# A change to a kernel

A Trainium2 kernel in Tile. Each change is traced through the code before it is run; then its result is given, and at the end why.

## The inputs

From the reference program:

~~~python
D_MODEL = 1024
BATCH = 1
SEQ = 512
DEPTH = 1
N_MEM = 256
D_MIX = D_MODEL
HEAD_DIM = 64
RET_WIDTH = D_MIX // 2
RWKV_WIDTH = D_MIX - RET_WIDTH
RET_HEADS = RET_WIDTH // HEAD_DIM
RWKV_HEADS = RWKV_WIDTH // HEAD_DIM
RET_CHUNK = 128
ROPE_BASE = 10000.0
DECAY_LORA = 64
AAA_LORA = 64
GATE_LORA = 160
RET_PROJ = 4 * RET_WIDTH
RWKV_PROJ = 3 * RWKV_WIDTH + DECAY_LORA + AAA_LORA + GATE_LORA
D_IN_PROJ = RET_PROJ + RWKV_PROJ
XATTN_HEADS = 4
XATTN_HEAD_DIM = D_MODEL // XATTN_HEADS
D_FF = 4 * D_MODEL
RMS_EPS = 1e-6
GN_EPS_RET = 1e-5
GN_EPS_RWKV = 64e-5
N_MIXERS = 4
N_HEADS_TOTAL = D_MODEL // HEAD_DIM
HPM = N_HEADS_TOTAL // N_MIXERS
GW = HPM * HEAD_DIM
MIX_WIDTH = GW * N_MIXERS
DIFF_QK_DIM = HEAD_DIM // 2
D_FF_2 = 2816
CONV_WIDTH = 3
NUM_BUCKETS = 32
MAX_EXACT = NUM_BUCKETS // 2
MAX_DISTANCE = 128
N_BIAS_HEADS = 2 * HPM
Q_BLOCK = 128
CMP_LEN = 32
CMP_STRIDE = 16
SEL_LEN = 64
N_SEL = 16
WINDOW = 512
FORCED_SCORE = 1.0e4
NEG = -1.0e30
EPS = 1e-6
def setup_inputs(seed=0):
    out = dict(first_inputs(seed))
    for name, value in second_inputs(seed + 1).items():
        if name != "x":
            out[name + "_2"] = value
    return out
def setup_inputs(seed=0):
    import zlib
    import numpy as np
    out = dict(_drawn_inputs(seed))
    spreads = {}
    factors = {'ret_gn_w': 2.909,
     'ret_gn_b': 6.914,
     'rwkv_w_up': 8.0,
     'rwkv_a0': 3.73,
     'rwkv_a_up': 3.728,
     'rwkv_k_k': 3.344,
     'rwkv_k_a': 2.977,
     'rwkv_gn_w': 3.242,
     'rwkv_gn_b': 8.0,
     'norm_xattn': 8.0,
     'norm_mem': 7.541,
     'norm_mix_g_2': 8.0,
     'norm_ffn_g_2': 8.0,
     'diff_qnorm_g_2': 8.0,
     'diff_knorm_g_2': 8.0,
     'diff_lambda_2': 24.256,
     'diff_subln_g_2': 41.865,
     'fox_qnorm_g_2': 8.0,
     'fox_knorm_g_2': 8.0,
     'fox_b_f_2': 36.571,
     'nsa_qnorm_g_2': 8.0,
     'nsa_knorm_g_2': 8.0,
     'ffn_conv_b_2': 23.691,
     'nsa_pe_2': 3.518}
    for name, (base, spread) in spreads.items():
        noise = np.random.default_rng([zlib.crc32(name.encode()), seed]).standard_normal(out[name].shape)
        drawn = base * np.exp(spread * noise) if base else spread * noise
        out[name] = __import__('jax').numpy.asarray(drawn.astype(out[name].dtype))
    for name, factor in factors.items():
        out[name] = (out[name] * factor).astype(out[name].dtype)
    return out
~~~

## The kernel

This version passes the check below. Parts that the changes do not touch are left out, as marked.

~~~python
import itertools
import math
from contextlib import ExitStack
import numpy as np
import concourse.bass as bass
import concourse.tile as tile
from concourse import mybir
F32 = mybir.dt.float32
F32R = mybir.dt.float32r
I32 = mybir.dt.int32
AF = mybir.ActivationFunctionType
OP = mybir.AluOpType
# ... lines 13 to 15 left out
S = 512
D = 1024
NT = 4
KT = 8
MEM = 256
FF = 4096
FF2 = 2816
EPS = 1e-6
# ... lines 24 to 31 stand in the diff
ADB = 2
ADQ = "scalar"
HOLD = (("mm", "mm", "mm", "ax"), ("ax", "ax"))
# ... lines 35 to 40 left out
BP = (0, 1, 2, 3)
# ... lines 42 to 60 left out
def _tables(x):
    f = np.float32
    sh = SH_PERM
    half = np.arange(128) // 64
# ... lines 65 to 70 left out
    t0["bones"] = (half[:, None] == half[None]).astype(f)
# ... lines 72 to 137 left out
def _chunk(w, cols, rows=None):
# ... lines 139 to 144 left out
    def add(w, cols, rows=None):
# ... lines 146 to 206 left out
def _pack(d):
    off, parts, o = {}, [], 0
    for n, a in d.items():
        a = np.ascontiguousarray(a)
        off[n] = (o, a.shape[1])
# ... lines 212 to 217 stand in the diff
        pool = lambda n, **k: ctx.enter_context(tc.tile_pool(name=n, **k))
        self.cst = pool("cst", bufs=1)
        self.wp = pool("wp", bufs=2)
        self.dr = pool("dr", bufs=1, space=DRAM)
        self.c = self.p = {}
        self.nc.scalar.preload_act_table_set(SILU)
        self.bias = {}
# ... lines 225 to 230 stand in the diff
        self.nc.scalar.dma_start(t, self.a[f"tab{i}"])
        for name, (o, w) in off.items():
            name = name[:-2] if name.endswith("_2") else name
            self.c[name] = t[:, o:o + w]
    def const(self, v, n=1):
        if v not in self.bias:
            t = self.cst.tile([128, 1], F32, name=f"b{len(self.bias)}")
            self.nc.gpsimd.memset(t, v)
            self.bias[v] = t
        return self.bias[v]
    def psum(self, **bufs):
        self.pbufs = bufs
        return self.tc.tile_pool(name="ps", bufs=1, space=PSUM, reuse_waits="tile")
    def bank(self, tag):
        return self.ps.tile([128, 512], F32, tag=tag, bufs=self.pbufs[tag], name=tag)
# ... lines 246 to 249 left out
    def act(self, out, in_, func=AF.Copy, **k):
        want = SETS.get(func)
        if want is None:
            return self.nc.scalar.activation(out=out, in_=in_, func=func, **k)
        if self.aset not in want:
            self.aset = want[0]
            load = self.nc.scalar.preload_act_table_set(self.aset).ins
            for x in self.aseg:
                self.after(load, x)
            self.aload, self.aseg = load, []
        i = self.nc.scalar.activation(out=out, in_=in_, func=func, **k)
        self.after(i.ins, self.aload)
        self.aseg.append(i.ins)
        return i
    def after(self, ins, first):
        dep = mybir.DependencyInfo(mybir.DependencyClass.NoSync, mybir.DependencyReason.DATA)
# ... lines 266 to 277 stand in the diff
        n = in_.shape[0]
        return self.nc.tensor.transpose(out, in_, self.c["ident"][:n, :n])
    def split(self, hi, lo, src):
        self.act(hi, src)
        self.tt(lo, src, hi.bitcast(F32), OP.subtract)
    def half(self, src, n, i):
        t = self.wp.tile([128, 1024], F32, tag="wraw", bufs=2, name="wraw")[:, :n]
        return t, src[:, i * n:(i + 1) * n]
    def halves(self, src):
        out = []
        for i in range(2):
            t, s = self.half(src, src.shape[1] // 2, i)
            self.nc.sync.dma_start(t, s)
            out.append(t)
        return out
    def fetch(self, nk, ncol, between=None):
        nc = self.nc
        n = nk * ncol
        src = self.a["weights"][self.woff:self.woff + 128 * n].rearrange("(p c) -> p c", p=128)
        self.woff += 128 * n
        hi, lo = [self.wp.tile([128, 2048], F32R, tag=t, name=t)[:, :n] for t in ("whi", "wlo")]
        for i in range(2):
            r, s = self.half(src, n // 2, i)
            for z in range(2 if between else 1):
                m = n // 4 if between else n // 2
# ... lines 303 to 309 stand in the diff
        return nk, ncol, v(hi), v(lo)
    def chunk(self):
        while len(self.wready) < 2 and self.plan:
            self.wready.append(self.fetch(*self.plan.pop(0)))
# ... lines 314 to 318 left out
    def gemm_t(self, acts, evac, n=512, base=0, kmajor=False, ks=None, sh=None, tag="mm", mid=None):
        nk, ncol, hi, lo = self.chunk()
        ah, al = acts
        if ks is not None:
            ah, al = (lambda k: acts[0](ks[k])), (lambda k: acts[1](ks[k]))
        cols = [slice(m * 128, m * 128 + 128) for m in range(ncol // 128)]
        if kmajor:
            bias = [()] * len(cols)
            if sh is not None:
                pool, s2 = sh
                pb = self.axps()[0:2, :ncol]
                for k in range(nk):
                    self.mm(pb, s2[:, k], hi[:, k], k == 0, False)
                    self.mm(pb, s2[:, k], lo[:, k], False, k == nk - 1)
# ... lines 333 to 335 left out
                for m, c in enumerate(cols):
# ... lines 337 to 341 left out
                bias = [(b[:, w + m:w + m + 1],) for m in range(len(cols))]
            tags = [tag] * len(cols) if isinstance(tag, str) else tag
            ps = [self.bank(z)[:, :n] for z in tags]
            for k in range(nk):
                if mid and k == mid[0]:
                    mid[1]()
                for c, o in zip(cols, ps):
                    self.mm3(o, hi[:, k, c], lo[:, k, c], ah(k), al(k), k == 0, k == nk - 1)
            self.flush()
            def drain(fn=evac):
# ... lines 352 to 355 left out
        else:
            drain = None
# ... lines 358 to 364 left out
        if not evac:
            return drain
        if kmajor:
            return drain()
        rest(evac, 0)
    def gemm_n(self, acts, evac, nt=NT, kmajor=False, tag="mm"):
        nk, ncol, hi, lo = self.chunk()
        ah, al = acts
        tok = lambda t: slice(128 * t, 128 * t + 128)
        if kmajor:
# ... lines 375 to 378 left out
            def drain(fn=evac):
                for t, o in enumerate(ps):
                    fn(t, 1, o.unsqueeze(1))
            return drain() if evac else drain
# ... lines 383 to 398 left out
        self.act(y, ms, AF.Ln, bias=self.const(eps))
        self.act(y, y, AF.Exp, scale=-0.5)
# ... lines 401 to 408 left out
    def first_norm(self, GA, p1, pr, xp):
# ... lines 410 to 420 left out
        drain = [self.gemm_n(self.acts_of(raw), None, kmajor=i == 0) for i in range(2)]
# ... lines 422 to 446 left out
        return self.acts_of(raw), tabs, scaled, rc, finish, drain
# ... lines 448 to 493 left out
    def ret_half(self, u, acts, rt, tabs, rc=None, finish=None, drain=None):
# ... lines 495 to 500 left out
        def rope(dst, scale):
            def evac(t0, n, ps):
# ... lines 503 to 508 left out
                for z in range(2):
                    sn = sins[:, t, z].unsqueeze(2).broadcast_to([128, n, 4, 32])
                    src = ps.rearrange("p i (h z e) -> p i h z e", z=2, e=32)[:, :, :, 1 - z]
# ... lines 512 to 527 left out
        if drain:
            drain[0](rope(qN, None))
            drain[1](rope(kN, gk))
# ... lines 531 to 616 left out
    def rwkv(self, acts, GA, p1, pers, rw):
# ... lines 618 to 620 left out
        lo, gl = self.rwkv_lora(acts)
# ... lines 622 to 710 left out
        self.act(Pt, sgw, AF.Exp, scale=-KAPPA, bias=self.const(OFFS))
        Q = sgw[:, :, 1:]
        ch = lambda t: t.rearrange("p (c i) -> p c i", i=64)
        self.act(Q, Q, AF.Exp, scale=KAPPA, bias=self.const(-OFFS))
# ... lines 715 to 717 left out
        self.act(sq, k, AF.Square, scale=p["k_k"][:, col])
# ... lines 719 to 722 left out
        self.act(rn, rn, AF.Ln, scale=2.0 ** 30)
        self.act(rn, rn, AF.Exp, scale=-0.5, bias=self.const(15.0 * math.log(2.0)))
# ... lines 725 to 748 left out
        to = self.pers.tile([128, 8, 32], F32, name=f"to{j}")
# ... lines 750 to 808 left out
    def rwkv_b(self, j):
# ... lines 810 to 812 left out
        src = self.tsc[j].rearrange("u b s t -> (u b) (s t)")
# ... lines 814 to 820 left out
        for s in range(31):
# ... lines 822 to 824 left out
            eng = nc.gpsimd if j in BP else nc.vector
# ... lines 826 to 829 left out
        dst = self.nsc[j].rearrange("u b (c q) t -> q (u b) c t", q=4)
# ... lines 831 to 834 left out
        W, bN, h2, pc, to = st["R"], st["bN"], st["h2"], st["pc"], st["to"]
# ... lines 836 to 925 left out
    def mem_kv(self, GA):
# ... lines 927 to 947 left out
        hh, hl, fh, fl = t[:, 0], t[:, 1], f[:, 0], f[:, 1]
# ... lines 949 to 972 left out
        return tuple(pool.tile([128, KT, S], F32R, tag=tag + z, name=tag + z) for z in "hl")
    def sumsq(self, pool, acc, k, src, scale=None, tag="sq", eng=None):
# ... lines 975 to 982 left out
        self.act(hi, src, AF.Copy, scale=scale)
        self.stt(lo, src, scale, hi.bitcast(F32), OP.mult, OP.subtract)
    def out_proj(self, GB, xp, y, o, X, drain):
# ... lines 986 to 992 left out
        for d in drain:
            d(ev)
        return h, acc
    def xattn(self, GA, GB, GC, xp, qp, X, h, acc):
        nc, c = self.nc, self.c
        kv = tuple(GC.tile([128, 4096], F32R, tag="GC" + z, name="GC" + z) for z in "hl")
        def reload(i):
            for z, raw in enumerate(self.halves(self.kvs[:, 2048 * i:2048 * i + 2048])):
                g = slice(2048 * i + 1024 * z, 2048 * i + 1024 * z + 1024)
                self.split(kv[0][:, g], kv[1][:, g], raw)
# ... lines 1003 to 1006 left out
        def scales():
# ... lines 1008 to 1011 left out
            half = xp.tile([128, NT], F32, name="qhalf")
# ... lines 1013 to 1023 left out
        def scores(hd, q):
            P = qp.tile([128, NT, MEM], F32, tag="xP", bufs=XPB, name="xP")
            for g in range(2):
# ... lines 1027 to 1035 left out
                sm = xp.tile([128, 2], F32, tag="xsm", bufs=2, name="xsm")
# ... lines 1037 to 1082 left out
    def mlp(self, GA, GB, GC, xp, mp, X, h, acc, p2):
# ... lines 1084 to 1087 left out
        s1 = xp.tile([128, S], F32, tag="acc", bufs=2, name="s1")
        s2 = xp.tile([128, S], F32, tag="acc2", name="s2")
# ... lines 1090 to 1119 left out
    def ada_step(self, ap, g, k):
# ... lines 1121 to 1123 left out
        src = self.a["ada"][2048 * 128 * (8 * g + k):2048 * 128 * (8 * g + k + 1)].rearrange("(p c) -> p c", p=128)
# ... lines 1125 to 1153 left out
    def shift_pair(self, pool, i):
        v = pool.tile([128, KT, 2], F32R, name=f"sh{i}")
        m = self.mods(i)
        self.act(v[:, :, 0], m)
        self.tt(v[:, :, 1], m, v[:, :, 0].bitcast(F32), OP.subtract)
        return v
    def second_norm(self, op, s1, s2):
        self.stt(s2, s1, EPS, s2, OP.mult, OP.add)
        q2 = self.axps()
        self.mm(q2, self.c["omean"], s2, True, True)
        return self.nrsqrt(op, q2, EPS * EPS, "comb")
    def final_scale(self, op, s1):
        q1 = self.axps()
        self.mm(q1, self.c["omean"], s1, True, True)
        return self.nrsqrt(op, q1, EPS, "rf"), self.halved(op, self.p["norm_final"], "gfin")
    def adaptive(self, h, X, A, r, sh, tmp):
        for k in range(KT):
            t = tmp[:, k]
            a, s = A[:, k:k + 1], sh[:, k:k + 1]
            self.stt(t, X[:, k], a, r, OP.mult, OP.mult)
            self.act(h[0][:, k], t, AF.Identity, bias=s)
            self.stt(h[1][:, k], t, s, h[0][:, k].bitcast(F32), OP.add, OP.subtract)
# ... lines 1176 to 1178 left out
        ps = self.axps()
# ... lines 1180 to 1184 left out
    def bias_view(self, t, x0, n, step=1):
        return t[:, 511 - x0::-step][:, :n]
    def bias_tile(self, t, h):
# ... lines 1188 to 1194 stand in the diff
        self.act(x, ps)
        self.act(sq, ps, AF.Square)
        def finish():
            ss = self.axps()
            self.mm(ss, c["bmean"] if d == 64 else c["bmean32"], sq, True, True)
# ... lines 1200 to 1205 stand in the diff
            finish()
    def flush(self):
        todo, self.pending = self.pending, []
        for f in todo:
            f()
    def soft_rows(self, pool, maps, fac, own=False):
        nc = self.nc
        nm = len(maps)
# ... lines 1214 to 1222 stand in the diff
                    nc.gpsimd.memset(e[:, n:], 0.0)
                e = e[:, :n]
            elif own:
                e = bias
            else:
                e = pool.tile([128, 512], F32, tag="E", bufs=self.nE, name="E")[:, :n]
            nc.vector.tensor_tensor_reduce(out=e, in0=ps, in1=bias, scale=1.0, scalar=-3.0e38,
                                           op0=OP.add, op1=OP.max, accum_out=mx[:, z:z + 1])
            E.append(e)
        self.ts(mx[:, :nm], mx[:, :nm], -1.0)
        for z in range(nm):
            self.act(E[z], E[z], AF.Exp, bias=mx[:, z:z + 1], accum_out=sm[:, z:z + 1])
        nc.vector.reciprocal(sm[:, :nm], sm[:, :nm])
        for f in fac:
            f(sm)
        return E, sm
    def weighted(self, pool, po, i, items):
        nc = self.nc
        PT = []
        for z, (P, row, v) in enumerate(items):
# ... lines 1243 to 1256 left out
            PT.append(t)
        blk = slice(128 * i, 128 * i + 128)
# ... lines 1259 to 1262 left out
        for z in range(0, len(items), 2):
            grp = list(range(z, min(z + 2, len(items))))
            for j in range(i + 1):
                for y in grp:
# ... lines 1267 to 1272 left out
                    o = po[64 * h:64 * h + 64, blk]
                    if v is None:
# ... lines 1275 to 1281 stand in the diff
        lam_init = 0.8 - 0.6 * math.exp(0.0)
        g = {}
        for z, (n, f) in enumerate((("dq", -0.5 * 32.0 ** -0.5), ("dk", -0.5), ("fq", -0.5 * 0.125), ("fk", -0.5),
                                    ("nq", -0.5 * 0.125), ("nkc", -0.5), ("nsw", -0.5),
# ... lines 1286 to 1299 stand in the diff
                    def early(m, ps, b):
                        self.tt(ts[m], ps, comb, OP.mult)
                        self.ts(ts[m], ts[m], b, scale, OP.add, OP.mult)
                    return drain(early)
                self.gemm_t(acts, ev, kmajor=kmajor, tag="pt" if kmajor else "mm")
            return ts, run
        def v_chunk():
            v = []
            def run():
                v.append(ap.tile([128, NT, 256], F32, tag="v", bufs=2, name="v"))
                self.gemm_n(acts, lambda t, n, ps: self.act(v[0][:, t:t + n], ps))
            return v, run
        def rows(hh, z=None):
            return slice(64 * hh, 64 * hh + 64) if z is None else slice(64 * hh + 32 * z, 64 * hh + 32 * z + 32)
# ... lines 1314 to 1327 stand in the diff
                    x = qa.tile([128, S], F32, tag="qkx", bufs=2, name="qkx")
                    self.act(x, ps)
                    nc.gpsimd.memset(kcx[:, :, :, 31:32], 0.0)
                    for z in range(2):
                        for e in range(2):
                            v = x[rows(z), e:]
                            src = bass.AP(v.tensor, v.offset, [list(v.ap[0]), [2, 16], [16, 31]])
# ... lines 1335 to 1345 stand in the diff
        def rest_chunk():
            dv.append(ap.tile([128, NT, 256], F32, tag="v", bufs=2, name="v"))
            halves = [self.chunk() for _ in range(2)]
            for t in range(NT):
                ps = self.mmps()[:, :400]
                for k in range(KT):
                    _, _, hi, lo = halves[k // 4]
                    tok = slice(128 * t, 128 * t + 128)
                    self.mm3(ps, acts[0](k)[:, tok], acts[1](k)[:, tok], hi[:, k % 4], lo[:, k % 4], k == 0, k == KT - 1)
# ... lines 1355 to 1357 left out
            self.act(gate, rest[:, :, 128:140], AF.Exp, scale=-1.0)
            self.ts(gate, gate, 1.0, None, OP.add)
            nc.vector.reciprocal(gate, gate)
        def bias_set(h0):
            ts = []
            for hd in range(4):
                t = ap.tile([128, 512], F32, tag="bt", bufs=4, name="bt")
                self.bias_tile(t, h0 + hd)
                ts.append(t)
# ... lines 1367 to 1371 left out
        nc.vector.tensor_reduce(lam[:, 0:2], lt, axis=AX.X, op=OP.add)
        self.act(lam[:, 0:2], lam[:, 0:2], AF.Exp)
        self.tt(lam[:, 2:3], lam[:, 1:2], lam[:, 0:1], OP.subtract)
        self.ts(lam[:, 3:4], lam[:, 2:3], lam_init, None, OP.subtract)
# ... lines 1376 to 1378 left out
        kc2 = ap.tile([128, 32], F32, name="kc2")
        vc = ap.tile([32, 64], F32, name="vc")
        self.vc = vc
        def phi_run():
            pc = self.axps()
            for z in range(2):
                for l in range(16):
                    f = 1024 * z + 64 * l
                    self.mm(pc[rows(z), 0:32], phi[:, f:f + 64], kcx[:, z, l], l == 0, l == 15)
# ... lines 1388 to 1394 left out
            for z in range(2):
                self.stt(kc2[rows(z)], kcv[0:64], g["nkc"][0:64], r[0:64], OP.mult, OP.mult)
# ... lines 1397 to 1403 stand in the diff
            for m in range(2):
                st = {}
# ... lines 1406 to 1421 stand in the diff
                                                  sm[:, 0:6].rearrange("p (b h) -> p b h", b=3), gv, OP.mult)]
                        if i == 0:
# ... lines 1424 to 1430 stand in the diff
                            st["po"] = self.bank("po")
                        E = st.pop(i)
                        full = lambda e: bass.AP(e.tensor, e.offset, [list(e.ap[0]), [1, 32]])
                        items = [(full(E[0]), 0, None), (full(E[1]), 1, None),
                                 (E[2], 0, vs), (E[3], 1, vs), (E[4], 0, vw), (E[5], 1, vw)]
                        self.weighted(ap, st["po"], i, items)
# ... lines 1437 to 1443 stand in the diff
            for m in range(2):
                st = {}
# ... lines 1446 to 1455 stand in the diff
                        for hh in range(2):
                            self.ts(E[2 * hh], E[2 * hh], sm[:, 2 * hh:2 * hh + 1])
                            self.stt(E[2 * hh], E[2 * hh + 1], sm[:, 2 * hh + 1:2 * hh + 2], E[2 * hh], OP.mult, OP.add)
                        st[i] = E
                    def s2(m=m, i=i, st=st):
                        if i == 0:
                            st["po"] = self.bank("po")
                        E = st.pop(i)
                        vh = heads_of(dv[0], 0)
                        self.weighted(ap, st["po"], i, [(E[0], 0, vh(2 * m)), (E[2], 1, vh(2 * m + 1))])
                        if i == NT - 1:
                            self.qk_norm(qa, st["po"], 64, g["sub"], [(o[:, m], slice(0, 128))])
                    yield s1, s2
        fq, fq_run = qk_chunk("q", 64, g["fq"])
        fk, fk_run = qk_chunk("k", 64, g["fk"])
        fv, fv_run = v_chunk()
        cq = ap.tile([128, NT, 4], F32, name="fcq")
        cum = ap.tile([4, S], F32, name="fcum")
        def f_setup():
            fl = qa.tile([128, S], F32, tag="qkx", bufs=2, name="fl")[0:4]
# ... lines 1476 to 1478 left out
            self.act(fl, pf[0:4], AF.Identity, bias=p["bf"][0:4])
            fa = qa.tile([128, S], F32, tag="qks", bufs=2, name="fa")[0:4]
            self.act(fa, fl, AF.Abs)
            self.act(fa, fa, AF.Exp, scale=-1.0)
            self.act(fa, fa, AF.Ln, bias=self.const(1.0)[0:4])
            self.stt(fl, fl, 0.0, fa, OP.min, OP.subtract)
# ... lines 1485 to 1489 left out
        def f_units():
            for m in range(2):
                st = {}
                for i in range(NT):
                    def s1(m=m, i=i, st=st):
                        maps = []
                        n = 128 * (i + 1)
                        for hh in range(2):
                            hd = 2 * m + hh
                            if i == 0:
                                pn = self.axps()
                                self.mm(pn, c["nsel"][0:4, 128 * hd:128 * hd + 128], cum, True, True)
                                st["n", hh] = ap.tile([128, S], F32, tag="bt", bufs=4, name="nck")
# ... lines 1503 to 1513 stand in the diff
                            st["po"] = self.bank("po")
                        E = st.pop(i)
                        vh = heads_of(fv[0], 0)
                        self.weighted(ap, st["po"], i, [(E[0], 0, vh(2 * m)), (E[1], 1, vh(2 * m + 1))])
                        if i == NT - 1:
                            self.act(o[:, 2 + m], st["po"])
                    yield s1, s2
        sv, sv_run = v_chunk()
        def s_units():
            for m in range(2):
                st = {}
                for i in range(NT):
                    def s1(m=m, i=i, st=st):
                        n = 128 * (i + 1)
                        E = []
                        for hh in range(2):
                            ps = self.axps()[:, :n]
                            self.mm(ps, sq_[m][rows(hh), 128 * i:128 * i + 128], sk[m][rows(hh), :n], True, True)
                            z = ap.tile([128, 512], F32, tag="E", bufs=self.nE, name="E")[:, :n]
                            self.tt(z, ps, c["negs"][:, 384 - 128 * i:512], OP.add)
                            a = ap.tile([128, 512], F32, tag="E", bufs=self.nE, name="E")[:, :n]
                            self.act(a, z, AF.Abs)
                            self.act(a, a, AF.Exp, scale=-1.0)
                            self.act(a, a, AF.Ln, bias=self.const(1.0))
                            self.stt(a, z, 0.0, a, OP.max, OP.add)
                            nc.vector.tensor_tensor_scan(a[:, ::-1], c["ones"][:, 0:1].broadcast_to([128, n]),
                                                         a[:, ::-1], 0.0, OP.mult, OP.add)
                            self.tt(z, z, a, OP.subtract, nc.gpsimd)
                            self.act(z, z, AF.Exp)
                            E.append(z)
                        st[i] = E
                    def s2(m=m, i=i, st=st):
                        if i == 0:
                            st["po"] = self.bank("po")
                        E = st.pop(i)
                        vh = heads_of(sv[0], 0)
                        self.weighted(ap, st["po"], i, [(E[0], 0, vh(2 * m)), (E[1], 1, vh(2 * m + 1))])
                        if i == NT - 1:
                            self.act(o[:, 4 + m], st["po"])
                    yield s1, s2
# ... lines 1554 to 1560 stand in the diff
        units = itertools.chain(s_units(), n_units(), d_units(), f_units())
        ahead = []
        for u in range(-LA, 32):
# ... lines 1564 to 1569 left out
            if nxt:
                nxt[0]()
                ahead.append(nxt[1])
            self.flush()
            if u >= 0:
# ... lines 1575 to 1580 stand in the diff
        acts = self.acts_of(h)
        gs = []
        for i in range(2):
            z = fp.tile([128, S + 2], F32, name=f"gs{i}")
            nc.gpsimd.memset(z[:, 0:2], 0.0)
            gs.append(z)
        f = 0
        for g, nk in enumerate((8, 8, 6)):
            u = self.pair(GA, "GA") if g % 2 == 0 else self.pair(GC, "GC")
            for i in range(nk):
                st = {}
                def ev(m, ps, b=None):
                    if m == 0:
# ... lines 1594 to 1596 left out
                        else:
                            self.tt(x[:, 2:], ps, r, OP.mult)
                            self.act(x[:, 2:], x[:, 2:], AF.Identity, bias=b)
                        t = fp.tile([128, S], F32, tag="ft", bufs=2, name="ft")
                        self.ts(t, x[:, 0:S], p["cw0"][:, f:f + 1], p["cb"][:, f:f + 1])
                        self.stt(t, x[:, 1:S + 1], p["cw1"][:, f:f + 1], t, OP.mult, OP.add)
                        self.stt(t, x[:, 2:S + 2], p["cw2"][:, f:f + 1], t, OP.mult, OP.add)
                        self.act(t, t, AF.Silu)
                        st["t"] = t
                    else:
# ... lines 1607 to 1609 left out
                        else:
                            v = fp.tile([128, S], F32, tag="ft", bufs=2, name="fv")
                            self.tt(v, ps, r, OP.mult)
                            self.stt(t, v, b, t, OP.add, OP.mult)
                        self.split(u[0][:, i], u[1][:, i], t)
                if f < RAW2:
                    drain[f](ev)
# ... lines 1617 to 1620 left out
            def ev2(m, ps):
                x = X[:, m]
                self.stt(x, ps, gt[:, m:m + 1], x, OP.mult, OP.add)
# ... lines 1624 to 1627 left out
    def run(self, plan, out):
        nc, tc = self.nc, self.tc
        self.plan = list(plan)
        d = lambda n, s: self.dr.tile(s, F32, name=n)
        self.tsc, self.nsc = d("tsc", [4, 8, 4, 32, 32]), d("nsc", [4, 8, 4, 32, 32])
        self.mns = d("mns", [128, KT, MEM])
# ... lines 1634 to 1639 stand in the diff
        pps = ExitStack()
        self.ps = pps.enter_context(self.psum(mm=3, ax=5))
        ga, xs = ExitStack(), ExitStack()
        GA = ga.enter_context(left("GA"))
        with right("p1") as p1:
            with right("pr") as pr:
                with right("xin") as xp, right("ret") as rt:
                    acts, tabs, scaled, rc, finish, drain = self.first_norm(GA, p1, pr, xp)
                    self.hgw = pr.tile([128, 4], F32, name="hgwr")
                    self.ts(self.hgw, self.p["ret_gn_w"], -0.5)
                    acts = self.ret_half(0, acts, rt, scaled, rc, finish, drain)
# ... lines 1651 to 1654 left out
            with right("pers") as pers, right("rw") as rw:
                y, o, drain = self.rwkv(acts, GA, p1, pers, rw)
                self.ada_setup()
            X = xs.enter_context(left("X")).tile([128, KT, S], F32, name="X")
            GB = xs.enter_context(left("GB"))
            xp = xs.enter_context(left("xp"))
            h, acc = self.out_proj(GB, xp, y, o, X, drain)
        gb = ExitStack()
        p2 = gb.enter_context(right("p2"))
        with right("bv") as bp:
            self.bias_tables(bp)
        with right("GC") as GC:
            with right("qp") as qp:
                h, acc = self.xattn(GA, GB, GC, xp, qp, X, h, acc)
            self.load_tables(p2, 3)
# ... lines 1670 to 1677 stand in the diff
        pps = ExitStack()
        self.ps = pps.enter_context(self.psum(mm=2, ax=3, pt=2, po=1))
        sh = (op, self.shift_pair(op, 0))
        h = self.pair(GA, "GA")
        norm = []
        def stats():
            norm.append(self.second_norm(op, s1, s2))
            self.adaptive(h, X, A, norm[0], self.mods(0), tmp)
        drain = self.gemm_t(self.acts_of(raw), None, kmajor=True, sh=sh, mid=(MID2, stats))
        comb, = norm
# ... lines 1688 to 1697 stand in the diff
        order = [0, 1, 4, 5, 6, 7, 2, 3]
        gt = self.mods(2)
        og = []
        with left("at") as ap:
            o = []
            def split_o():
                self.flush()
                og.append(self.pair(GA, "GA"))
                for z, k in enumerate(order[:6]):
                    self.split(og[0][0][:, z], og[0][1][:, z], o[0][:, k])
            def ev(m, ps):
                X = xl[0]
                self.stt(X[:, m], ps, gt[:, m:m + 1], X[:, m], OP.mult, OP.add)
            def partial(i):
                return lambda: self.gemm_t(self.acts_of(og[0]), ev, base=2 * i)
# ... lines 1713 to 1719 stand in the diff
        pps.close()
        og, o, X = og[0], o[0], xl[0]
        for z, k in enumerate(order[6:]):
            self.split(og[0][:, 6 + z], og[1][:, 6 + z], o[:, k])
        with left("GB2") as GB, left("GC2") as GC, right("fp") as fp, self.psum(mm=5, ax=3) as self.ps:
            raw = self.pair(GC, "GC")
            A = fp.tile([128, KT], F32, name="n3A")
            self.ts(A, self.mods(4), -0.5, -0.5)
            self.tt(A, A, self.p["norm_ffn_g"], OP.mult)
            def ev2(m, ps):
                x = X[:, m]
# ... lines 1731 to 1733 left out
            for i in range(2):
                self.gemm_t(self.acts_of(og), ev2, base=4 * i, ks=[6, 7])
# ... lines 1736 to 1738 left out
            def stats():
                ss = self.axps()
                self.mm(ss, self.c["omean"], acc, True, True)
                rs.append(self.nrsqrt(fp, ss, EPS, "r3"))
                tmp = op.tile([128, KT, S], F32, tag="o", name="h3t")
                self.adaptive(h, X, A, rs[0], self.mods(3), tmp)
            if RAW2 == 2:
                drain = [self.gemm_t(self.acts_of(raw), None, kmajor=True, sh=sh)]
                stats()
                drain.append(self.gemm_t(self.acts_of(raw), None, kmajor=True, sh=sh))
            else:
                drain = [self.gemm_t(self.acts_of(raw), None, kmajor=True, sh=sh, mid=(MID, stats))]
            self.ffn2(GA, GC, fp, X, drain, rs[0], h, out)
        gb.close()
        ga.close()
def kernel(**inputs):
# ... lines 1755 to 1770 left out
    phi = x["nsa_phi_w_2"][0].reshape(2, 16, 2, 64, 64).transpose(2, 3, 0, 1, 4)
# ... lines 1772 to 1782 left out
~~~

## The check

Each version is built for the chip and then run in the instruction-level simulator with its race detector on. The run must end, and the outputs must be finite and agree with the reference within bounds. A version can fail by a data race, a semaphore race, a deadlock, NaN or inf, wrong values, a read of memory that it has not written, or a refusal by the build. The simulator fills memory that was never written with NaN and refuses most reads of bytes that still belong to an earlier tile. Tile gives a tile its slot at its first write; tiles of one tag take their slots in the order in which the code first writes them, while other ready work may be reordered; a deadlock over slots is found when the kernel is built.

## Change 1, to the kernel above

~~~diff
--- before.py
+++ after.py
@@ -24,8 +24,18 @@
 LNEXP, SILU, SIGM = "natural_log_exp_and_others", "silu_and_others", "sigmoid_and_others"
 SETS = {AF.Ln: (LNEXP,), AF.Exp: (LNEXP,), AF.Silu: (SILU,), AF.Sin: (SILU,), AF.Sigmoid: (SIGM,), AF.Tanh: (SIGM, SILU)}
 NE = 10
+KB = 1
+QR = 4
+NP = (0, 1)
+RP = ()
+FP = ()
+FA = ()
+QE = "gpsimd"
+SE = "gpsimd"
+LE = "gpsimd"
+WP = ()
 PEND = 1
-FI = (0, 1, 3, 4, 9, 12, 15, 17, 19, 22, 23, 24, 25, 27, 30, 32)
+FI = (1, 1, 1, 2, 9, 12, 15, 17, 19, 22, 22, 24, 24, 27, 27, 30, 32)
 LA = 2
 RAW2 = 1
 MID = 2
@@ -212,6 +222,11 @@
         o += a.shape[1]
         parts.append(a)
     return off, np.ascontiguousarray(np.concatenate(parts, axis=1))
+class _Halves:
+    def __init__(self, tiles):
+        self.tiles = tiles
+    def __getitem__(self, i):
+        return self.tiles[i[1] // 4][:, i[1] % 4]
 class _Program:
     def __init__(self, tc, ctx, a, offs):
         self.tc, self.nc, self.a, self.ctx, self.offs = tc, tc.nc, a, ctx, offs
@@ -225,6 +240,7 @@
         self.woff = 0
         self.aset, self.aload, self.aseg = None, None, []
         self.wready, self.pending = [], []
+        self.wpool = ()
     def load_tables(self, pool, i):
         off, n = self.offs[i]
         t = pool.tile([128, n], F32, name=f"tab{i}")
@@ -266,12 +282,12 @@
         self.tc.add_manual_dep(ins, first.name, dep, reason="table")
     def tt(self, out, a, b, op, eng=None):
         return (eng or self.nc.vector).tensor_tensor(out, a, b, op=op)
-    def ts(self, out, a, s1, s2=None, op0=OP.mult, op1=OP.add):
+    def ts(self, out, a, s1, s2=None, op0=OP.mult, op1=OP.add, eng=None):
         if s2 is None:
-            return self.nc.vector.tensor_scalar(out, a, s1, None, op0=op0)
+            return (eng or self.nc.vector).tensor_scalar(out, a, s1, None, op0=op0)
         return self.nc.vector.tensor_scalar(out, a, s1, s2, op0=op0, op1=op1)
-    def stt(self, out, a, s, b, op0, op1):
-        return self.nc.vector.scalar_tensor_tensor(out, a, s, b, op0=op0, op1=op1)
+    def stt(self, out, a, s, b, op0, op1, eng=None):
+        return (eng or self.nc.vector).scalar_tensor_tensor(out, a, s, b, op0=op0, op1=op1)
     def mm(self, out, lhsT, rhs, start, stop, **k):
         return self.nc.tensor.matmul(out, lhsT, rhs, start=start, stop=stop, **k)
     def tr(self, out, in_):
@@ -303,7 +319,8 @@
                 c = slice(z * m, (z + 1) * m)
                 d = slice(i * n // 2 + z * m, i * n // 2 + (z + 1) * m)
                 self.nc.sync.dma_start(r[:, c], s[:, c])
-                self.split(hi[:, d], lo[:, d], r[:, c])
+                self.act(hi[:, d], r[:, c])
+                self.tt(lo[:, d], r[:, c], hi[:, d].bitcast(F32), OP.subtract, self.nc.gpsimd if i in self.wpool else None)
                 if between:
                     between(2 * i + z)
         v = lambda t: t.rearrange("p (k c) -> p k c", k=nk)
@@ -1188,7 +1205,7 @@
         src = self.bsc
         ap = bass.AP(src.tensor, src.offset + 640 * h, [[1, 128], [1, 512]])
         self.nc.gpsimd.dma_start(t, ap)
-    def qk_norm(self, pool, ps, d, gain, outs):
+    def qk_norm(self, pool, ps, d, gain, outs, post=None):
         c = self.c
         x = pool.tile([128, S], F32, tag="qkx", bufs=2, name="qkx")
         sq = pool.tile([128, S], F32, tag="qks", bufs=2, name="qks")
@@ -1200,6 +1217,8 @@
             r = self.nrsqrt(pool, ss, EPS, "qks", bufs=2)
             for o, rows in outs:
                 self.stt(o, x[rows], gain[rows], r[rows], OP.mult, OP.mult)
+            if post:
+                post()
         if PEND:
             self.pending.append(finish)
         else:
@@ -1214,9 +1233,10 @@
         mx = pool.tile([128, 8], F32, tag="mx", bufs=3, name="mx")
         sm = pool.tile([128, 8], F32, tag="sm", bufs=3, name="sm")
         E = []
-        for z, (q, k, i, n, bias) in enumerate(maps):
+        for z, (q, k, n, bias) in enumerate(maps):
             ps = self.axps()[:, :n]
-            self.mm(ps, q[:, 128 * i:128 * i + 128], k[:, :n], True, True)
+            for x, y in enumerate(k):
+                self.mm(ps, q, y[:, :n], x == 0, x == len(k) - 1)
             if n <= 32:
                 e = pool.tile([128, 32], F32, tag="Es", bufs=4, name="Es")
                 if n < 32:
@@ -1275,7 +1295,7 @@
                         self.mm(o, self.vc, PT[y], st, sp)
                     else:
                         self.mm(o, v[j], PT[y][:, 128 * j:128 * j + 128], st, sp)
-    def block2_attn(self, drain, comb, x2, reload, qa):
+    def block2_attn(self, drain, comb, phi, reload, half, qa):
         nc, c, p = self.nc, self.c, self.p
         self.nE = NE
         gains = qa.tile([128, 12], F32, name="gains")
@@ -1286,14 +1306,23 @@
                                     ("sub", -0.5 * (1.0 - lam_init)))):
             g[n] = gains[:, z:z + 1]
             self.ts(g[n], p[n], f)
-        def qk_chunk(n, d, gain, scale=None, drain=None):
+        def spill(t, dst):
+            for w in range(2):
+                z = ap.tile([128, S], F32R, tag="E", bufs=self.nE, name="hl")
+                if w:
+                    self.tt(z, t, hi.bitcast(F32), OP.subtract)
+                else:
+                    self.act(z, t)
+                    hi = z
+                getattr(nc, SE).dma_start(dst[w], z.bitcast(F32))
+        def qk_chunk(n, d, gain, scale=None, drain=None, post=None):
             ts = []
             def run(kmajor=False):
                 pool = qa if n == "q" else ap
-                ts.extend(pool.tile([128, S], F32, tag=f"{n}{m}", bufs=2, name=f"{n}{m}") for m in range(2))
+                ts.extend(pool.tile([128, S], F32, tag=f"{n}{m}", bufs=2 if n == "q" else KB, name=f"{n}{m}") for m in range(2))
                 def ev(m, ps):
                     if d:
-                        self.qk_norm(qa, ps, d, gain, [(ts[m], slice(0, 128))])
+                        self.qk_norm(qa, ps, d, gain, [(ts[m], slice(0, 128))], post and (lambda: post(m, ts[m])))
                     else:
                         self.act(ts[m], ps, AF.Copy, scale=scale)
                 if drain:
@@ -1314,14 +1343,26 @@
         sq_, sq_run = qk_chunk("q", 0, None, 0.125, drain)
         sk, sk_run = qk_chunk("k", 0, None, 1.0)
         sq_run()
+        self.wpool = WP
         h, ap, op, ol, fill = yield
         acts = self.acts_of(h)
         sk_run(True)
-        nq, nq_run = qk_chunk("q", 64, g["nq"])
-        ks2 = qa.tile([128, S], F32, name="ks2")
-        kw2 = qa.tile([128, S], F32, name="kw2")
-        xf = x2.rearrange("p k s -> p (k s)")
-        phi, kcx = xf[:, :2048], xf[:, 2048:3072].rearrange("p (z m b) -> p z m b", z=2, b=32)
+        def load_n():
+            nst.append(half("nst", F32R).rearrange("p (b w) s -> p b w s", w=2))
+            for z in range(2):
+                for b in range(2):
+                    getattr(nc, LE).dma_start(nst[0][rows(z), b].bitcast(F32), self.nks[:, rows(b)].rearrange("w p s -> p w s"))
+        def query(src, i, ws):
+            n = 128 // len(ws) // 32 * 32
+            t = ap.tile([128, 512], F32R, tag="qr", bufs=QR, name="qr").rearrange("p (h s) -> p h s", s=128)
+            for x, w in enumerate(ws):
+                getattr(nc, QE).dma_start(t[n * x:n * x + n, :128 // n].bitcast(F32),
+                                    src[w].rearrange("(h p) s -> p h s", p=n)[:, :, 128 * i:128 * i + 128])
+            return t
+        nst = []
+        nq, nq_run = qk_chunk("q", 64, g["nq"], post=lambda m, t: spill(t, self.nqs[m]))
+        ks = qa.tile([128, S], F32, name="ks")
+        kcx = half("kcx").rearrange("p k s -> p (k s)")[:, :1024].rearrange("p (z m b) -> p z m b", z=2, b=32)
         def nk_run():
             def ev(m, ps):
                 if m == 0:
@@ -1335,11 +1376,9 @@
                             pe = p["pe"][rows(z), e::2].unsqueeze(2).broadcast_to([64, 16, 31])
                             self.tt(kcx[rows(e), z, :, 0:31], src, pe, OP.add)
                 else:
-                    self.qk_norm(qa, ps, 64, g["nsw"], [
-                        (ks2[0:64], slice(0, 64)), (ks2[64:128], slice(0, 64)),
-                        (kw2[0:64], slice(64, 128)), (kw2[64:128], slice(64, 128))])
+                    self.qk_norm(qa, ps, 64, g["nsw"], [(ks, slice(0, 128))], lambda: spill(ks, self.nks))
             self.gemm_t(acts, ev)
-        dq, dq_run = qk_chunk("q", 32, g["dq"])
+        dq, dq_run = qk_chunk("q", 32, g["dq"], post=lambda m, t: spill(t, self.dqs[m]))
         rest = ap.tile([128, NT, 144], F32, name="rest")
         gate = ap.tile([128, NT, 12], F32, name="gate")
         dv = []
@@ -1397,7 +1436,7 @@
             pv = self.axps()
             nc.tensor.transpose(pv[0:32, 0:64], kcv[64:128, :], c["ident"][64:128, 64:128])
             self.act(vc, pv[0:32, 0:64])
-            reload()
+            load_n()
         nb = bias_set(4)
         def n_units():
             vs, vw = heads_of(rest, 0)(0), heads_of(rest, 64)(0)
@@ -1406,16 +1445,17 @@
                 for i in range(NT):
                     def s1(m=m, i=i, st=st):
                         maps = []
+                        blk = slice(128 * i, 128 * i + 128)
+                        qr = query(self.nqs[m], i, (0, 1))
                         for b in range(3):
                             for hh in range(2):
                                 bt = nb[2 * m + hh]
-                                q = nq[m][rows(hh)]
                                 if b == 0:
                                     n = 7 + 8 * i
-                                    maps.append((q, kc2[rows(hh)], i, n, self.bias_view(bt, 415 - 128 * i, n, 16)))
+                                    maps.append((nq[m][rows(hh), blk], [kc2[rows(hh)]], n, self.bias_view(bt, 415 - 128 * i, n, 16)))
                                 else:
                                     n = 128 * (i + 1)
-                                    maps.append((q, (ks2 if b == 1 else kw2)[rows(hh)], i, n,
+                                    maps.append((qr[:, hh], [nst[0][:, b - 1, w] for w in range(2)], n,
                                                  self.bias_view(bt, 384 - 128 * i, n)))
                         gv = gate[:, i].rearrange("p (b h) -> p b h", b=3)[:, :, 2 * m:2 * m + 2]
                         fac = [lambda sm: self.tt(sm[:, 0:6].rearrange("p (b h) -> p b h", b=3),
@@ -1424,7 +1464,7 @@
                             fac.append(lambda sm: self.tt(sm[:, 0:2], sm[:, 0:2], c["cvalid"].broadcast_to([128, 2]), OP.mult))
                         E, sm = self.soft_rows(ap, maps, fac)
                         for z in range(6):
-                            self.ts(E[z], E[z], sm[:, z:z + 1])
+                            self.ts(E[z], E[z], sm[:, z:z + 1], eng=nc.gpsimd if z in NP else None)
                         st[i] = E
                     def s2(m=m, i=i, st=st):
                         if i == 0:
@@ -1437,7 +1477,15 @@
                         if i == NT - 1:
                             self.act(o[:, 6 + m], st["po"])
                     yield s1, s2
-        dk, dk_run = qk_chunk("k", 32, g["dk"])
+        def load_d(m):
+            db[m] = half("dst", F32R)
+            for x, w in enumerate((0, 0, 1)):
+                getattr(nc, LE).dma_start(db[m][32 * x:32 * x + 32].bitcast(F32), self.dks[m, w].rearrange("(r p) s -> p r s", p=32))
+        def post_dk(m, t):
+            spill(t, self.dks[m])
+            if m == 0:
+                load_d(0)
+        dk, dk_run = qk_chunk("k", 32, g["dk"], post=post_dk)
         db = {}
         def d_units():
             db["t"] = bias_set(0)
@@ -1446,10 +1494,13 @@
                 for i in range(NT):
                     def s1(m=m, i=i, st=st):
                         maps = []
+                        if i == m == 0:
+                            load_d(1)
+                        qr = query(self.dqs[m], i, (0, 1, 0))
                         for hh in range(2):
                             for z in range(2):
-                                r = rows(hh, z)
-                                maps.append((dq[m][r], dk[m][r], i, 128 * (i + 1),
+                                r = 2 * hh + z
+                                maps.append((qr[0:96, r], [db[m][0:96, r]], 128 * (i + 1),
                                              self.bias_view(db["t"][2 * m + hh], 384 - 128 * i, 128 * (i + 1))))
                         fac = [lambda sm: self.ts(sm[:, 1:4:2], sm[:, 1:4:2], nlam)]
                         E, sm = self.soft_rows(ap, maps, fac)
@@ -1503,11 +1554,14 @@
                                 self.act(st["n", hh], pn)
                             bt = ap.tile([128, 512], F32, tag="E", bufs=self.nE, name="fbt")
                             self.stt(bt[:, :n], st["n", hh][:, :n], cq[:, i, hd:hd + 1],
-                                     c["neg"][:, 384 - 128 * i:512], OP.add, OP.add)
-                            maps.append((fq[m][rows(hh)], fk[m][rows(hh)], i, n, bt[:, :n]))
+                                     c["neg"][:, 384 - 128 * i:512], OP.add, OP.add, nc.gpsimd if hh in FP else None)
+                            maps.append((fq[m][rows(hh), 128 * i:n], [fk[m][rows(hh)]], n, bt[:, :n]))
                         E, sm = self.soft_rows(ap, maps, [], True)
                         for z in range(2):
-                            self.ts(E[z], E[z], sm[:, z:z + 1])
+                            if z in FA:
+                                self.act(E[z], E[z], AF.Copy, scale=sm[:, z:z + 1])
+                            else:
+                                self.ts(E[z], E[z], sm[:, z:z + 1])
                         st[i] = E
                     def s2(m=m, i=i, st=st):
                         if i == 0:
@@ -1554,7 +1608,7 @@
         sv_run()
         o = op.tile([128, KT, S], F32, tag="o", name="o")
         ol.append(o)
-        todo = [nq_run, nk_run, rest_chunk, phi_run, dq_run, dk_run, f_setup, fq_run, fk_run, fv_run] + fill
+        todo = [nq_run, nk_run, rest_chunk, phi_run, dq_run, dk_run, f_setup, fq_run, fk_run, fv_run, reload] + fill
         fills = {}
         for u, f in zip(FI, todo):
             fills.setdefault(u, []).append(f)
@@ -1575,6 +1629,7 @@
                 ahead.pop(0)()
         for f in fills.get(32, ()):
             f()
+        self.wpool = ()
         yield
     def ffn2(self, GA, GC, fp, X, drain, r, h, out):
         nc, p = self.nc, self.p
@@ -1634,6 +1689,8 @@
         self.rts, self.qbs, self.ybs = d("rts", [4, 128, S]), d("qbs", [4, 128, 8, 64]), d("ybs", [4, 128, 2, S])
         self.kvs, self.xs, self.yrs = d("kvs", [128, 4096]), d("xs", [128, 4096]), d("yrs", [128, 2048])
         self.bsc = d("bsc", [8, 640])
+        self.nqs, self.nks = d("nqs", [2, 2, 128, S]), d("nks", [2, 128, S])
+        self.dqs, self.dks = d("dqs", [2, 2, 128, S]), d("dks", [2, 2, 128, S])
         right = lambda n: tc.tile_pool(name=n, bufs=1, side="right", reuse_waits="tile")
         left = lambda n: tc.tile_pool(name=n, bufs=1, reuse_waits="tile")
         x3 = lambda ap: ap.rearrange("p (k s) -> p k s", s=S)
@@ -1670,8 +1727,9 @@
             with right("mp") as mp:
                 s1, s2, A, raw = self.mlp(GA, GB, GC, xp, mp, X, h, acc, p2)
         xp2 = gb.enter_context(right("X2"))
-        X2 = xp2.tile([128, KT, S], F32, tag="x", name="phi")
-        nc.scalar.dma_start(X2.rearrange("p k s -> p (k s)")[:, :2048], self.a["phi"])
+        half = lambda n, dt=F32: xp2.tile([128, 4, S], dt, tag="x", bufs=2, name=n)
+        phi = half("phi").rearrange("p k s -> p (k s)")
+        nc.scalar.dma_start(phi, self.a["phi"])
         op = gb.enter_context(right("O"))
         tmp = op.tile([128, KT, S], F32, tag="o", name="h2t")
         pps.close()
@@ -1688,10 +1746,12 @@
         rf, gfin = self.final_scale(op, s1)
         xl = []
         def reload():
-            xl.append(xp2.tile([128, KT, S], F32, tag="x", name="X2"))
-            nc.scalar.dma_start(xl[0], x3(self.xs))
+            t = [half(f"X{i}") for i in range(2)]
+            for i in range(2):
+                nc.scalar.dma_start(t[i], x3(self.xs)[:, 4 * i:4 * i + 4])
+            xl.append(_Halves(t))
         qa = ExitStack()
-        attn = self.block2_attn(drain, comb, X2, reload, qa.enter_context(right("qa")))
+        attn = self.block2_attn(drain, comb, phi, reload, half, qa.enter_context(right("qa")))
         next(attn)
         xs.close()
         acc = op.tile([128, S], F32, name="acc")
@@ -1713,7 +1773,7 @@
             def residual():
                 X = xl[0]
                 for k in range(KT):
-                    self.stt(X[:, k], X[:, k], gfin[:, k:k + 1], rf, OP.mult, OP.mult)
+                    self.stt(X[:, k], X[:, k], gfin[:, k:k + 1], rf, OP.mult, OP.mult, nc.gpsimd if k in RP else None)
             fill = [residual, split_o] + [partial(i) for i in range(4)]
             attn.send((h, ap, op, o, fill))
             qa.close()
~~~

### Trace

1. Hunks in order.
   - Constants: `KB`, `QR`, `NP`, empty `RP/FP/FA/WP`, queue names, and a 17-entry `FI`.
   - `_Halves`: indexes two tiles by `i[1]`.
   - `wpool`; `eng=` on `ts` and `stt`; `fetch` writes out `split` in full.
   - `qk_norm`: gains `post`.
   - `soft_rows`: takes ready-sliced q and a list of keys.
   - `spill`: E-tag F32R hi/lo tiles to DRAM `nqs/nks/dqs/dks`.
   - `qk_chunk`: k tags get `KB`=1 slot.
   - `load_n`, `query` (tag `qr`, 4 slots) and `load_d`.
   - `ks` replaces `ks2/kw2`.
   - `reload` moves from `phi_run` to the fill list.
   - Tag `x` becomes two 8 KiB halves instead of one 16 KiB tile.

2. Constants. `todo` holds 11 functions plus `fill` with residual, split_o and four partials, 17 in all, and `FI` has 17. The placement is nq, nk, rest at 1; phi 2; dq 9; dk 12; f_setup 15; fq 17; fk 19; fv and reload 22; residual and split_o 24; partials 27, 27, 30, 32. The weight chunks are taken in the same order as before, since phi, f_setup and reload take none. The plan still matches.

3. `fetch`, `ts`, `stt`. With `WP=()` the engine argument is None, so the act and subtract equal the former `split`. `FP`, `FA` and `RP` are empty. Only `NP=(0,1)` moves work: `E[0]`, `E[1]` times `sm[:, z:z+1]` on GpSimd. Those are `Es` tiles and a [128,1] scalar, all SBUF, so the engine's ban on PSUM is not touched.

4. Does `spill` keep the right tiles in its late closures? `m` is the argument of `ev`, so `lambda: post(m, ts[m])` binds per call. In `spill`, w=0 writes `z` through act and sets `hi=z`; w=1 subtracts `hi.bitcast(F32)`. `dst[w]` is [128,512] for `nqs[m]`, `nks` and `dks[m]`. `ap` is bound at the yield before the first spill runs. Names and shapes hold.

5. `query` for n. `ws=(0,1)` gives n=64. Rows 0..63 get hi and 64..127 get lo, as `t[..., :2]` from `(h p) s -> p h s`, shape [64,2,128]. `qr[:, hh]` uses only the written pair. `nst` is [128,2,2,512]; its four DMAs cover z=0,1 by b=0,1, each [64,2,512] with w the hi/lo index, so every byte is filled. The sum over w gives (qhi+qlo)·khi + (qhi+qlo)·klo. For b=1 the rows are 0..63 of `ks`, formerly `ks2`; for b=2, rows 64..127, formerly `kw2`. The product is right.

6. `query` for d. `ws=(0,1,0)` gives 128//3=42, 42//32*32=32, four heads. `t[0:96]` holds hi, lo, hi; `dst` holds hi, hi, lo from `(0,0,1)`. Index r=2hh+z selects source rows 32r, which is `rows(hh,z)`. Are the unwritten partitions 96..127 read? The matmul takes `qr[0:96, r]` and `db[m][0:96, r]`, so no. Products hi·hi + lo·hi + hi·lo lose only lo·lo. For f, `fq[m][rows(hh), 128*i:n]` has 128 columns with n=128(i+1).

7. Are the DRAM bytes written before they are read in program order? nk's norm sits in `pending`; the flush in trip u=1 (at latest u=2, if fills follow it) comes before `phi_run`'s end at u=2 calls `load_n`. `rest_chunk` does not read `nks`. `nqs` is spilled near u=1 and first queried at unit 8, whose s1 is made at u=6. dq at 9 and dk at 12 precede unit 16's s1 at u=14. `load_d(0)` directly follows its spill; `load_d(1)` is at unit 16. Two DMAs on one queue are not ordered, as the Trainium skill says on its DMA page, but these are tiles of pool `dr`, so Tile adds the waits. Lines 1564 to 1569 are left out; the offset `LA=2` is taken from `range(-LA, 32)`.

8. Tag `x`, two slots, first-write order: phi, kcx, nst, db0, db1, X0, X1.
   - nst needs phi free: phi's matmuls in `phi_run` precede `load_n()`.
   - db0 at u=12 needs kcx free, also last read in `phi_run`.
   - db1 at unit 16 needs nst free: the last n s1 is unit 15, made before it.
   - X0 needs db0, last read by unit 19.
   - X1 needs db1, last read by unit 23, made at u=21, while `reload` runs at u=22.

   No tile waits on a reader written after it.

9. Does E (10 slots) deadlock with the spills? At u=12 the n units hold up to 4 each; two pending units hold 8, and a spill needs 2, freed by its DMA. If a third unit's s1 comes first, the need is 12 against 10, and the later writes wait for s2 of the oldest unit. That s2 reads its E and v, and needs neither a spill tile nor a spill result. A spill's hi held while lo waits also blocks nothing in s2. This closes as progress.

10. Tags `k0/k1` with one slot: sk is last read by unit 7 (s1 at u=5), dk is written at 12; dk is read only by its spill, fk is written at 19. `q` with two slots: dq replaces sq at 9; nq is last read by unit 15 at u=13, before fq at 17. `qr` tiles are read within their own s1, four slots. `v`: fv at 22 replaces sv, done by u=7; its first s2 is at u=24.

11. `_Halves`: printed uses are `X[:, k]` and `X[:, m]`, tuple indices with an integer second, mapping to halves m//4. Each half is loaded from `x3(self.xs)[:, 4*i:4*i+4]`. Residual at 24 follows reload at 22. Some uses of X in `ffn2` are left out. `nc` exists in `run`. The `o[:, 1]` norm pending at u=23 is flushed by `split_o`.

12. Phi is exactly 4·512=2048 columns; kcx uses 2·16·32=1024. kcx column 31 is memset as before. Engine operands: F32R pairs on both matmul sides; DMAs use `bitcast(F32)`, so no cast arises. Whether the builder wants another mark that DMA-loaded F32R is rounded, the Trainium skill does not say; the values were rounded by the spill's writes.

13. Space: `qr` +8 KiB, k tags −4 KiB, `ks` −2 KiB, tag `x` unchanged, so about +2 KiB per partition. The total cannot be formed from the printed lines.

14. Weighing: no fault was found. The riskiest access is the tag `x` rotation for `reload` against the d keys; it closes because unit 23's s1 is written at u=21, before fill 22. Remaining risk lies in space and in unprinted uses of X. A pass is forecast.

Verdict before the run: it passes the check (chance of passing: 75 in 100).

### Result

The version passed the check.

## Why change 1 passed

A near version was refused by the build:

~~~text
ValueError: only gpsimd can initiate dmas that cast (dtypes that differ, or float32r to float32r), but attempted to cast in_=AP(tensor=Tile(name='hl_8589', shape=VecI64([128, 512]), dtype=dt.float32r, base_partition=0, manual_sbuf_range=None, manual_base_name=None, donated_from=None), offset=0, ap=[[512, 128], [1, 512]], const_val=None, runtime_checks=(), dep_tracking_offset=None) to out=AP(tensor=Tile(name='nqs_74', shape=VecI64([2, 2, 128, 512]), dtype=dt.float32r, base_partition=0, manual_sbuf_range=None, manual_base_name=None, donated_from=None), offset=0, ap=[[512, 128], [1, 512]], const_val=None, runtime_checks=(), dep_tracking_offset=None)
  line 1218, in finish: post()
[cut]
~~~

From that version to this one (the hunks that bear on the fault; 3 others are left out):

~~~diff
--- before.py
+++ after.py
@@ -28,7 +28,10 @@
 QR = 4
 NP = (0, 1)
+RP = ()
+FP = ()
+FA = ()
 QE = "gpsimd"
-SE = "sync"
-LE = "sync"
+SE = "gpsimd"
+LE = "gpsimd"
 WP = ()
 PEND = 1
@@ -1312,5 +1315,5 @@
                     self.act(z, t)
                     hi = z
-                getattr(nc, SE).dma_start(dst[w], z)
+                getattr(nc, SE).dma_start(dst[w], z.bitcast(F32))
         def qk_chunk(n, d, gain, scale=None, drain=None, post=None):
             ts = []
@@ -1349,10 +1352,10 @@
             for z in range(2):
                 for b in range(2):
-                    getattr(nc, LE).dma_start(nst[0][rows(z), b], self.nks[:, rows(b)].rearrange("w p s -> p w s"))
+                    getattr(nc, LE).dma_start(nst[0][rows(z), b].bitcast(F32), self.nks[:, rows(b)].rearrange("w p s -> p w s"))
         def query(src, i, ws):
             n = 128 // len(ws) // 32 * 32
             t = ap.tile([128, 512], F32R, tag="qr", bufs=QR, name="qr").rearrange("p (h s) -> p h s", s=128)
             for x, w in enumerate(ws):
-                getattr(nc, QE).dma_start(t[n * x:n * x + n, :128 // n],
+                getattr(nc, QE).dma_start(t[n * x:n * x + n, :128 // n].bitcast(F32),
                                     src[w].rearrange("(h p) s -> p h s", p=n)[:, :, 128 * i:128 * i + 128])
             return t
@@ -1478,5 +1481,5 @@
             db[m] = half("dst", F32R)
             for x, w in enumerate((0, 0, 1)):
-                getattr(nc, LE).dma_start(db[m][32 * x:32 * x + 32], self.dks[m, w].rearrange("(r p) s -> p r s", p=32))
+                getattr(nc, LE).dma_start(db[m][32 * x:32 * x + 32].bitcast(F32), self.dks[m, w].rearrange("(r p) s -> p r s", p=32))
         def post_dk(m, t):
             spill(t, self.dks[m])
@@ -1684,7 +1690,6 @@
         self.kvs, self.xs, self.yrs = d("kvs", [128, 4096]), d("xs", [128, 4096]), d("yrs", [128, 2048])
         self.bsc = d("bsc", [8, 640])
-        r = lambda n, s: self.dr.tile(s, F32R, name=n)
-        self.nqs, self.nks = r("nqs", [2, 2, 128, S]), r("nks", [2, 128, S])
-        self.dqs, self.dks = r("dqs", [2, 2, 128, S]), r("dks", [2, 2, 128, S])
+        self.nqs, self.nks = d("nqs", [2, 2, 128, S]), d("nks", [2, 128, S])
+        self.dqs, self.dks = d("dqs", [2, 2, 128, S]), d("dks", [2, 2, 128, S])
         right = lambda n: tc.tile_pool(name=n, bufs=1, side="right", reuse_waits="tile")
         left = lambda n: tc.tile_pool(name=n, bufs=1, reuse_waits="tile")
~~~

The place most easily broken is the trip of the hi/lo pairs through DRAM. `spill` makes `z` as an `F32R` tile, and `nqs`, `nks`, `dqs`, `dks` are created by `d(...)`, which is F32. Every DMA on that path views its F32R side as F32: `dma_start(dst[w], z.bitcast(F32))` on the store, and `.bitcast(F32)` on the destinations in `load_n`, `query` and `load_d`. Both sides then have one dtype, so the transfer is a plain copy.

The near version declared the DRAM tiles F32R and stored `z` unviewed with `SE = "sync"`. The message states the rule: only gpsimd may start a casting DMA, and float32r to float32r counts as a cast. The Trainium skill's DMA page agrees: a float32r source is read as float32, so a float32r destination always casts, and casting is tied to the software path. The message names the `hl` to `nqs` store, reached through `post()`.

This version also sets `SE` and `LE` to `"gpsimd"`. By the quoted rule the F32 views and the F32 DRAM tiles together make the copy legal on any queue; that variant was not run. The slot order of tag `x` closes separately: unit 23's first stage is written before `reload`.

On a chip. No chip run of this version is shown, and a pass in the simulator leaves that open.

The trace in hindsight. The forecast was right. Step 12 decided the dtype question: "DMAs use `bitcast(F32)`, so no cast arises". It did not name the F32 DRAM tiles or the builder's rule on float32r to float32r.

Step 9's "n units hold up to 4 each" holds: the widest b=0 map has 7 + 8·3 = 31 columns, so `n <= 32` sends both b=0 maps to tag `Es`, which leaves 4 E tiles per unit. Recounted, steps 2, 8, 10 and 12 hold as well: 17 entries, two halves, 2048 and 1024 columns. 

Steps 7, 8 and 10 rest partly on the left-out loop lines, step 11 on unprinted uses of X, step 13 on an unformed total. The pass settles for the checker the doubts over space, F32R marking and E slots.

To carry over. When F32R tiles are spilled to DRAM and reloaded, check the dtype of both sides of every DMA: float32r to float32r counts as a cast that only gpsimd may start, while F32 views on both sides make it a plain copy.
